# A change to a kernel

A Trainium2 kernel in Tile. Each change is traced through the code before it is run; then its result is given, and at the end why.

## The inputs

From the reference program:

~~~python
D_MODEL = 2048
BATCH = 1
SEQ = 512
DEPTH = 1
DEC_BATCH = 8
DEC_SEQ = 8
PAST_LEN = 1024
PAGE_SIZE = 128
N_RET_HEADS = 8
RET_DK = 128
RET_DV = 128
RET_CHUNK = 128
ROPE_BASE = 10000.0
N_DIFF_HEADS = 8
DIFF_D = 64
DIFF_DV = 2 * DIFF_D
Q_BLOCK = 128
N_BUCKETS = 32
MAX_EXACT = N_BUCKETS // 2
MAX_DISTANCE = 128
N_MEM = 256
N_XHEADS = 4
X_HEAD_DIM = 128
D_FF = -(-8 * D_MODEL // (3 * 256)) * 256
RMS_EPS = 1e-6
RET_W = N_RET_HEADS * RET_DV
DIFF_W = N_DIFF_HEADS * DIFF_DV
MIX_WIDTH = RET_W + DIFF_W
IN_COLS = (N_RET_HEADS * RET_DK, N_RET_HEADS * RET_DK, RET_W, RET_W,
           N_DIFF_HEADS * 2 * DIFF_D, N_DIFF_HEADS * 2 * DIFF_D, DIFF_W)
D_IN = sum(IN_COLS)
IN_SPLITS = tuple(int(v) for v in np.cumsum(IN_COLS)[:-1])
kernel_name = 'hymba_retention_diffattn_decoder_step'
~~~

The reference program's inputs, by name, type and shape:

~~~text
x_prompt: float32 [1, 512, 2048]
x_sample: float32 [8, 8, 2048]
cache_k: float32 [1, 80, 128, 8, 128]
cache_v: float32 [1, 80, 128, 8, 128]
state_ret: float32 [1, 8, 8, 128, 128]
cache_mem_k: float32 [1, 8, 256, 4, 128]
cache_mem_v: float32 [1, 8, 256, 4, 128]
page_table: int32 [8, 8]
mem_prompt: float32 [1, 256, 2048]
rel_bias: float32 [32, 8]
norm_pre_mix: float32 [1, 2048]
norm_post_mix: float32 [1, 2048]
norm_pre_x: float32 [1, 2048]
norm_post_x: float32 [1, 2048]
norm_pre_ffn: float32 [1, 2048]
norm_post_ffn: float32 [1, 2048]
norm_mem: float32 [1, 2048]
w_in: float32 [1, 2048, 7168]
w_out: float32 [1, 2048, 2048]
ret_gn: float32 [1, 1024]
diff_gn: float32 [1, 1024]
lam_q1: float32 [1, 64]
lam_k1: float32 [1, 64]
lam_q2: float32 [1, 64]
lam_k2: float32 [1, 64]
w_xq: float32 [1, 2048, 512]
w_xk: float32 [1, 2048, 512]
w_xv: float32 [1, 2048, 512]
w_xo: float32 [1, 512, 2048]
w_gate: float32 [1, 2048, 5632]
w_up: float32 [1, 2048, 5632]
w_down: float32 [1, 5632, 2048]
~~~

## The kernel

This version passes the check below. Parts that the changes do not touch are left out, as marked.

~~~python
import math
from contextlib import ExitStack
from types import SimpleNamespace
import numpy as np
import concourse.bacc as bacc
import concourse.bass as bass
import concourse.tile as tile
from concourse import mybir
from concourse._compat import with_exitstack
from concourse.bass_utils import run_bass_kernel_spmd
from concourse.masks import make_identity
F32 = mybir.dt.float32
F32R = mybir.dt.float32r
I32 = mybir.dt.int32
U32 = mybir.dt.uint32
AF = mybir.ActivationFunctionType
ALU = mybir.AluOpType
AX = mybir.AxisListType
PSUM = bass.MemoryType.PSUM
DRAM = bass.MemoryType.DRAM
P = 128
D = 2048
KT = D // P
TP, NB, TS = 512, 8, 8
NS = NB * TS
T = TP + NS
HN = T // 2
PAST = 1024
NPG = PAST // P
NPHYS = 80
NMEM = 256
XH = 4
DFF = 5632
FT = DFF // P
NFC = 5
EPS = 1e-6
LAM_INIT = 0.8 - 0.6 * math.exp(-0.3 * 0)
NEG = -1e30
BW = 640
GPM, GQM, GPX, GQX, GPF, GQF, GMEM, GRET, GDIF = 0, 16, 32, 48, 64, 80, 96, 112, 120
@with_exitstack
def step_kernel(ctx: ExitStack, tc: tile.TileContext, a: dict, o: dict):
    nc = tc.nc
    V, S, G, TE, SY = nc.vector, nc.scalar, nc.gpsimd, nc.tensor, nc.sync
    def act(out, in_, func, **kw):
        S.activation(out, in_, func, **kw)
    cp = ctx.enter_context(tc.tile_pool(name="cp", bufs=1))
    wp = ctx.enter_context(tc.tile_pool(name="wp", bufs=2))
    tg = ctx.enter_context(tc.tile_pool(name="tg", bufs=5))
    ap_ = ctx.enter_context(tc.tile_pool(name="acts", bufs=1))
    dp = ctx.enter_context(tc.tile_pool(name="dp", bufs=1, space=DRAM))
    ident = cp.tile([P, P], F32, name="ident")
    make_identity(nc, ident)
    ones = cp.tile([P, P], F32, name="ones")
    G.memset(ones, 1.0)
    epst = cp.tile([P, 1], F32, name="epst")
    G.memset(epst, EPS)
    gains = cp.tile([P, 128], F32, name="gains")
    SY.dma_start(gains, a["gains"])
    mixd = dp.tile([KT, P, T], F32, name="mixd")
    x1d = dp.tile([KT, P, T], F32, name="x1d")
    x2d = dp.tile([KT, P, T], F32, name="x2d")
    fd = dp.tile([FT, P, T], F32, name="fd")
    def bank(name):
        return pa.tile([P, 512], F32, tag="a", name=name)
    def t576(name):
        return tg.tile([P, T], F32, tag="t576", name=name)
    def halves(t):
        return t.rearrange("p (h n) -> p h n", h=2)
    def wraw(src, name, n=1024):
        raw = wp.tile([P, 1024], F32, tag="wraw", name=f"wr_{name}", bufs=3)
        SY.dma_start(raw[:, :n], src.rearrange("p a b -> p (a b)") if len(src.shape) == 3 else src)
        return raw[:, :n]
    def wsplit(raw, name, n=1024):
        hi = wp.tile([P, 1024], F32R, tag="whi", name=f"wh_{name}")[:, :n]
        act(hi, raw, AF.Copy)
        lo = wp.tile([P, 1024], F32R, tag="wlo", name=f"wl_{name}")[:, :n]
        V.tensor_tensor(lo, raw, hi.bitcast(F32), ALU.subtract)
        r = "p (k c) -> p k c"
        return hi.rearrange(r, c=P), lo.rearrange(r, c=P)
    def wload(src, name, n=1024):
        return wsplit(wraw(src, name, n), name, n)
    def split(hi, lo, src, gain=None):
        if gain is None:
            act(hi, src, AF.Copy)
            V.tensor_tensor(lo, src, hi.bitcast(F32), ALU.subtract)
        else:
            act(hi, src, AF.Copy, scale=gain)
            V.scalar_tensor_tensor(lo, src, gain, hi.bitcast(F32), ALU.mult, ALU.subtract)
    def xhalves(hi, lo):
        return (hi[:, :HN], lo[:, :HN]), (hi[:, HN:], lo[:, HN:])
    def mm3(outs, w, x, start, stop):
        whi, wlo = w
        for i, (ws, xi) in enumerate(((whi, 0), (whi, 1), (wlo, 0))):
            for po, h in outs:
                TE.matmul(po, ws, x[h][xi], start=start and i == 0, stop=stop and i == 2)
    def dpair(name):
        t = pd.tile([P, 2, 512], F32, tag="d", name=name)
        outs = [(t[:, 0, :HN], 0), (t[:, 1, :HN], 1)]
        return outs, [(t[:, :, :HN], halves)]
    def apair(name, bk=None):
        t0, t1 = (bk or bank)(name + "a"), (bk or bank)(name + "b")
        outs = [(t0[:, :HN], 0), (t1[:, :HN], 1)]
        return outs, [(t0[:, :HN], lambda t: t[:, :HN]), (t1[:, :HN], lambda t: t[:, HN:T])]
    def gemm_block(src, xs, evac, name, order=None):
        nk = len(xs)
        order = list(range(nk)) if order is None else order
        outs, parts = dpair(name)
        ws = None
        for i in range(nk):
            if i % 8 == 0:
                ws = wload(src[order[i] // 8], f"{name}_{i}")
            k = order[i]
            mm3(outs, (ws[0][:, k % 8, :], ws[1][:, k % 8, :]), xs[k], i == 0, i == nk - 1)
        evac(parts)
    def gemm_group(src, xs, evacs, name, order, prep, prs=None, pre=None, raw=None):
        nb = len(evacs)
        if prs is None:
# ... lines 119 to 134 left out
        for j in range(nb):
            evacs[j](prs[j][1] if raw is None else None)
    def raw_evac(dst, parts, eng=0):
        for i, (ps, vw) in enumerate(parts):
            if i % 2 < eng:
                V.tensor_copy(vw(dst), ps)
            else:
                act(vw(dst), ps, AF.Copy)
    def bcast_rstd(accs, out, n, width, tag, bk=None, dve=True):
        accs = accs if isinstance(accs, list) else [accs]
        bk = bk or bank
        cw = next(c for c in (128, 96, 64) if width % c == 0)
        nch = width // cw
        pr = bk(f"{tag}_pr")
        for i in range(nch):
            for j, acc in enumerate(accs):
                TE.matmul(
                    pr[:cw, i : i + 1],
                    acc[:, i * cw : (i + 1) * cw],
                    ones[:, 0:1],
                    start=j == 0,
                    stop=j == len(accs) - 1,
                )
        r = cp.tile([P, 8], F32, tag="rsm", name=f"{tag}_r", bufs=2)
        act(r[:cw, :nch], pr[:cw, :nch], AF.Sqrt, scale=1.0 / n, bias=epst[:cw])
        V.reciprocal(r[:cw, :nch], r[:cw, :nch])
        if dve:
            V.tensor_tensor(
                out[:cw].rearrange("p (c j) -> p c j", j=cw),
                ident[:cw, :cw].unsqueeze(1).to_broadcast([cw, nch, cw]),
                r[:cw, :nch].unsqueeze(2).to_broadcast([cw, nch, cw]),
                ALU.mult,
            )
        else:
            for i in range(nch):
                act(out[:cw, i * cw : (i + 1) * cw], ident[:cw, :cw], AF.Copy, scale=r[:cw, i : i + 1])
        nh = (width + 511) // 512
        w = width // nh
        pbs = [bk(f"{tag}_ps{i}") for i in range(nh)]
        for i in range(nh):
            TE.matmul(pbs[i][:, :w], ones[:cw], out[:cw, i * w : (i + 1) * w], start=True, stop=True)
        for i in range(nh):
            o_ = out[:, i * w : (i + 1) * w]
            if i == nh - 1 and dve:
                V.tensor_copy(o_, pbs[i][:, :w])
            else:
                act(o_, pbs[i][:, :w], AF.Copy)
    SL = [f"ac{i}" for i in range(32)] + [f"sx{i}" for i in range(24)]
    spool = {}
    def slot(i, name, dtype=F32):
        pool = ap_ if i < 32 else spool["s2"]
        return pool.tile([P, T], dtype, tag=SL[i], name=name)
    acts = [None] * KT
    def new_act(k, nm):
        hi, lo = slot(k, f"{nm}h{k}", F32R), slot(16 + k, f"{nm}l{k}", F32R)
        acts[k] = xhalves(hi, lo)
        return hi, lo
    NAT = list(range(KT))
    def opslot(op, st):
        return op * 8 + st
    O11, O2H, O2L, OAH, OAL, OBH, OBL = range(7)
    O21, OT2, OT1, OT3, OT4, O22 = range(1, 7)
    SO = [k for st in range(8) for k in (st, st + 8)]
    def hl(t):
        return t[:, :HN], t[:, HN:]
    def strassen_env(fp, fbank):
# ... lines 201 to 204 left out
        def w2(name):
            return fp.tile([P, 1024], F32, tag="wraw2", name=name, bufs=3)
        def mkpair(oh, ol, st, src, e0, e1):
            hi = slot(opslot(oh, st), f"oph{oh}_{st}", F32R)
            lo = slot(opslot(ol, st), f"opl{ol}_{st}", F32R)
            split(hi, lo, src)
            p = xhalves(hi, lo)
            ops[e0][st], ops[e1][st] = p
            return p
        def put_x(k, y, gain):
# ... lines 215 to 218 left out
            if k < 8:
# ... lines 220 to 222 left out
                p1 = hl(fp.tile([P, T], F32R, tag="b12", name=f"b12_{st}", bufs=2))
# ... lines 224 to 227 left out
        def build_t(st):
            b11, b12 = xgs[st][:, :HN], xgs[st][:, HN:]
            b21, b22 = xgs[st + 8][:, :HN], xgs[st + 8][:, HN:]
            ta = fp.tile([P, T], F32, tag="tt", name=f"ta{st}", bufs=2)
            tb = fp.tile([P, T], F32, tag="tt", name=f"tb{st}", bufs=2)
            V.tensor_tensor(ta[:, :HN], b12, b11, ALU.subtract)
            V.tensor_tensor(ta[:, HN:], b22, ta[:, :HN], ALU.subtract)
            V.tensor_tensor(tb[:, :HN], b22, b12, ALU.subtract)
            V.tensor_tensor(tb[:, HN:], b21, ta[:, HN:], ALU.subtract)
            mkpair(OAH, OAL, st, ta, OT1, OT2)
            mkpair(OBH, OBL, st, tb, OT3, OT4)
        def wsplit3(raw, name):
            i = wturn[0] % 3
            wturn[0] += 1
            if i < 2:
                return wsplit(raw, name)
            hi = fp.tile([P, 1024], F32R, tag="whi3", name=f"wh_{name}")
            act(hi, raw, AF.Copy)
            lo = fp.tile([P, 1024], F32R, tag="wlo3", name=f"wl_{name}")
            V.tensor_tensor(lo, raw, hi.bitcast(F32), ALU.subtract)
            r = "p (k c) -> p k c"
            return hi.rearrange(r, c=P), lo.rearrange(r, c=P)
        def strassen(b0, b1, nm):
            def raw2(name, src=None):
                t = w2(f"w2_{name}")
                if src is not None:
                    SY.dma_start(t, src.rearrange("p a b -> p (a b)"))
                return t
            X, Y, Z = fbank(f"X{nm}"), fbank(f"Y{nm}"), fbank(f"Z{nm}")
            def prod(bk, w, op, first):
                for st in range(8):
                    for i, (wx, xi) in enumerate(((0, 0), (0, 1), (1, 0))):
                        TE.matmul(
                            bk[:, :HN],
                            w[wx][:, st, :],
                            ops[op][st][xi],
                            start=first and st == 0 and i == 0,
                            stop=st == 7 and i == 2,
                            skip_group_check=True,
                        )
            def ctmp(name):
                return fp.tile([P, HN], F32, tag="ctmp", name=f"{name}{nm}", bufs=4)
# ... lines 270 to 299 left out
    with ExitStack() as pha:
        cA = pha.enter_context(tc.tile_pool(name="cA", bufs=1))
        rstd = cA.tile([P, T], F32, name="rstd")
        qd = dp.tile([8, P, T], F32, name="qd")
        gd = dp.tile([8, P, T], F32, name="gd")
        rawd = dp.tile([4, P, T], F32, name="rawd")
        kdec = cA.tile([P, 16], F32, name="kdec")
        bdm = cA.tile([NS, NB], F32, name="bdm")
        ph1 = pha.enter_context(ExitStack())
        spool["s2"] = ph1.enter_context(tc.tile_pool(name="s2a", bufs=1))
        fa = ph1.enter_context(tc.tile_pool(name="fa", bufs=1))
        pf1 = ph1.enter_context(tc.tile_pool(name="pf1", bufs=8, space=PSUM))
        def fb1(name):
            return pf1.tile([P, 512], F32, tag="f", name=name)
        e1 = strassen_env(fa, fb1)
        acc = fa.tile([P, T], F32, name="acc0")
        def prep_x(k):
            xk = t576(f"x{k}")
            SY.dma_start(xk, a["xT"][k])
            e1.put_x(k, xk, gains[:, GPM + k : GPM + k + 1])
            if k == 0:
                act(acc, xk, AF.Square)
            else:
                act(xk, xk, AF.Square)
                G.tensor_tensor(acc, acc, xk, ALU.add)
# ... lines 325 to 337 left out
        for st in range(8):
            e1.build_t(st)
        lamv = cA.tile([64, 4], F32, name="lamv")
        SY.dma_start(lamv, a["lam"])
        lamp = cA.tile([64, 2], F32, name="lamp")
# ... lines 343 to 345 left out
        lame = cA.tile([P, 2], F32, name="lame")
        act(lame, lps[:, :2], AF.Exp)
        ncoef = cA.tile([P, 2], F32, name="ncoef")
# ... lines 349 to 351 left out
        dgn = cA.tile([P, 8], F32, name="dgn")
# ... lines 353 to 357 left out
        io = cA.tile([P, 1], I32, name="io")
        G.iota(io, pattern=[[0, 1]], base=0, channel_multiplier=2)
        iof = cA.tile([P, 2], F32, name="iof")
# ... lines 361 to 363 left out
        for g in range(2):
            ix = cA.tile([P, NB * NPG], U32, name=f"idx{g}")
            V.tensor_scalar(ix, ptf, 256.0, iof[:, g : g + 1], ALU.mult, ALU.add)
            idx.append(ix)
        rb33 = cA.tile([33, 8], F32, name="rb33")
# ... lines 369 to 372 left out
        biasd = [dp.tile([P, BW], F32, name=f"biasd{h}") for h in range(8)]
        br8d = dp.tile([8, BW], F32, name="br8d")
        def prep_bias():
            row = e1.w2("brow")[:8, :BW]
            p0, p1 = fb1("bp0"), fb1("bp1")
            TE.matmul(p0[:8], rb33, ohp[:, :512], start=True, stop=True)
            TE.matmul(p1[:8, : BW - 512], rb33, ohp[:, 512:], start=True, stop=True)
            act(row[:, :512], p0[:8], AF.Copy)
            act(row[:, 512:], p1[:8, : BW - 512], AF.Copy)
            SY.dma_start(br8d, row)
            for h in range(8):
                SY.dma_start(biasd[h], br8d[h : h + 1, :].to_broadcast([P, BW]))
        rb4 = cA.tile([P, 8], F32, name="rb4")
        SY.dma_start(rb4, a["rel_bias4"])
        msel = cA.tile([P, 2, 32], F32, name="msel")
        SY.dma_start(msel, a["msel"])
        newm = cA.tile([P, 16], F32, name="newm")
# ... lines 390 to 392 left out
        selc = cA.tile([P, 64], F32, name="selc")
# ... lines 394 to 396 left out
        def gate_out(h, t):
            V.tensor_tensor(t, t, rstd, ALU.mult)
            act(t, t, AF.Silu)
            S.dma_start(gd[h], t)
        def fin_in(b, t):
            h = b % 8
            if b >= 48 or 40 <= b < 48:
                V.tensor_tensor(t, t, rstd, ALU.mult)
                S.dma_start(o["vT" if b >= 48 else "kT"][h], t)
            elif b >= 32:
                V.scalar_tensor_tensor(t, t, 0.125, rstd, ALU.mult, ALU.mult)
                S.dma_start(qd[h], t)
            elif b >= 24:
                gate_out(h, t)
            else:
                S.dma_start(rawd[3], t)
        units = [(32 + h, 40 + h) for h in range(8)] + [(48 + 2 * i, 49 + 2 * i) for i in range(4)]
        units += [(25, 26), (27, 28), (29, 30), (31, 1)]
        for n, (b0, b1) in enumerate(units):
            steps = e1.strassen(a["w_in"][b0], a["w_in"][b1], f"in{n}")
            next(steps)
            if n == 0:
                bcast_rstd(acc, rstd, D, T, "rs0", fb1, dve=False)
                gate_out(0, inr[3])
            ts = next(steps)
            if n == 1:
                prep_bias()
# ... lines 424 to 426 left out
        pctx = ctx.enter_context(ExitStack())
        pd = pctx.enter_context(tc.tile_pool(name="pd", bufs=2, space=PSUM))
        pa = pctx.enter_context(tc.tile_pool(name="pa", bufs=3, space=PSUM))
        pu_ = pctx.enter_context(tc.tile_pool(name="pu", bufs=1, space=PSUM))
        tA = pha.enter_context(tc.tile_pool(name="tA", bufs=2))
        def t512(name):
            return tA.tile([P, 512], F32, tag="t512", name=name, bufs=8)
        def small(name, w=2):
            return tA.tile([P, 8], F32, tag="small", name=name, bufs=8)[:, :w]
        def kvt(name, w=1024):
            return tA.tile([P, 1024], F32, tag="kv", name=name, bufs=4)[:, :w]
        for st in range(8):
            t = t576(f"xh{st}")
            SY.dma_start(t[:, :HN], a["xT"][st][:, HN:])
            p1 = hl(slot(opslot(OAH, st), f"xh{st}", F32R))
# ... lines 442 to 448 left out
        msb = [None, None]
        def evac_mul(dst, parts, src):
            for ps, vw in parts:
                V.tensor_tensor(vw(dst), ps, vw(src), ALU.mult)
        def prep_samples(g):
            qbd[g] = tA.tile([P, NB * 128 + 16], F32, tag="qbd", name=f"qbd{g}", bufs=1)
            G.memset(qbd[g], 0.0)
            kts[g] = tA.tile([P, 4, NS], F32, tag="kts", name=f"kts{g}", bufs=1)
            vts[g] = tA.tile([NS, 4, P], F32, tag="vts", name=f"vts{g}", bufs=1)
            msb[g] = tA.tile([P, 4, NS], F32, tag="msb", name=f"msb{g}", bufs=1)
            qv = qbd[g][:, 16:].rearrange("p (b h c) -> p b h c", b=NB, h=4)
            pvs = sbank(f"vns{g}")
            for hh in range(4):
                h = 4 * g + hh
                qs = tA.tile([P, 2, NS], F32, tag="qs", name=f"qs{h}", bufs=2)
# ... lines 464 to 471 left out
        def load_bias(h):
            tb = t512(f"tb{h}")
            d = biasd[h]
            SY.dma_start(tb, bass.AP(tensor=d.tensor, offset=d.offset + 127, ap=[[BW - 1, P], [1, 512]]))
            return tb
        def prep_sample_bias(g):
            near = tA.tile([P, 512], F32, tag="near", name=f"near{g}", bufs=1)
            wt = tA.tile([P, 128], F32, tag="wt", name=f"wt{g}", bufs=1)
            G.memset(wt, NEG)
            p0, p1 = bank(f"sb0_{g}"), bank(f"sb1_{g}")
            for i in range(2):
                ohs = kvt(f"ohs{g}_{i}", 520)
                SY.dma_start(ohs, a["oh_s"][i])
                lt = tA.tile([P, 4, 32], F32, tag="lt", name=f"lt{g}_{i}", bufs=1)
# ... lines 486 to 501 left out
            return near, wt
        def norm_rows(on, src, ss):
            act(ss, ss, AF.Sqrt, scale=1.0 / P, bias=epst)
            V.reciprocal(ss, ss)
            V.tensor_tensor(
                on.rearrange("p (c v) -> p c v", c=4),
                src.rearrange("p (c v) -> p c v", c=4),
                ss.unsqueeze(2).to_broadcast([P, 4, P]),
                ALU.mult,
            )
        def to_cols(on, nm):
            pt = bank(f"nt_{nm}")
            for i in range(4):
                TE.transpose(pt[:, i * P : (i + 1) * P], on[:, i * P : (i + 1) * P], ident)
            return pt
        def norm_store(on, ss, dst, gcol, nm):
            norm_rows(on, on, ss)
            pt = to_cols(on, nm)
            om = t512(f"om_{nm}")
            act(om, pt, AF.Copy, scale=gcol)
            S.dma_start(dst, om)
        def diff_prompt(h):
            q, k, v = (tA.tile([P, TP], F32, tag=f"p{c}", name=f"p{c}{h}", bufs=1) for c in "qkv")
# ... lines 525 to 529 left out
            pv = bank(f"vn{h}")
            for i in range(4):
                TE.transpose(pv[:, i * P : (i + 1) * P], v[:, i * P : (i + 1) * P], ident)
            vn = t512(f"vn{h}")
            V.tensor_copy(vn, pv)
            on = t512(f"on{h}")
            ss = small(f"ss{h}", 4)
            for qb in range(4):
                nk = P * (qb + 1)
                mx, nmx, sm, cf = (small(f"{n}{h}_{qb}") for n in ("mx", "nm", "sm", "cf"))
                pr = []
                for m in range(2):
                    ps = bank(f"s{h}_{qb}_{m}")
                    rows = slice(64 * m, 64 * m + 64)
                    TE.matmul(ps[:, :nk], q[rows, qb * P : (qb + 1) * P], k[rows, :nk], start=True, stop=True)
                    st = t512(f"p{h}_{qb}_{m}")
                    V.tensor_tensor_reduce(
                        st[:, :nk], ps[:, :nk], tb[:, 512 - nk :], 1.0, -3e38, ALU.add, ALU.max, mx[:, m : m + 1]
# ... lines 548 to 560 left out
                pt = bank(f"at{h}_{qb}")
                for i in range(qb + 1):
                    TE.transpose(pt[:, i * P : (i + 1) * P], pr[0][:, i * P : (i + 1) * P], ident)
                at = t512(f"at{h}_{qb}")
                act(at[:, :nk], pt[:, :nk], AF.Copy)
                po = bank(f"po{h}_{qb}")
                for i in range(qb + 1):
                    TE.matmul(
                        po[:, :P], at[:, i * P : (i + 1) * P], vn[:, i * P : (i + 1) * P], start=i == 0, stop=i == qb
                    )
                V.tensor_copy(on[:, qb * P : (qb + 1) * P], po[:, :P])
                sq = tA.tile([P, P], F32, tag="ssq", name=f"sq{h}_{qb}", bufs=1)
                act(sq, po[:, :P], AF.Square, accum_out=ss[:, qb : qb + 1])
            norm_store(on, ss, mixd[8 + h][:, :TP], dgn[:, h : h + 1], f"d{h}")
        def kv_load(src, b, g, c, name):
            t = kvt(name).rearrange("p (j n) -> p j n", j=2)
            for j in range(2):
                pg = b * NPG + 2 * c + j
                G.indirect_dma_start(
                    t[:, j, :], None, src, bass.IndirectOffsetOnAxis(ap=idx[g][:, pg : pg + 1], axis=0)
                )
            return t
        def sbank(name):
            return pu_.tile([P, 512], F32, tag="u", name=name)
        def ssmall(name, w=2):
            return tA.tile([P, 8], F32, tag="smallu", name=name, bufs=8)[:, :w]
        def sample_pair(b0, g):
            nm = f"u{g}_{b0}"
            near, wt = sbias[g]
            pr = tA.tile([P, PAST + NS], F32, tag="sp", name=f"p{nm}", bufs=1)
            mx = ssmall(f"mx{nm}", 3)
            def qcols(bb, hh):
                c0 = ((b0 + bb) * 4 + hh) * 32 + 16 * (1 - bb)
                return qbd[g][:, c0 : c0 + 32]
# ... lines 595 to 633 left out
            nmx, sm, cs = ssmall(f"nm{nm}", 1), ssmall(f"sm{nm}", 1), tA.tile([P, 64], F32, tag="cs", name=f"cs{nm}")
# ... lines 635 to 643 left out
            at = tA.tile([P, 9 * 64 + 24], F32, tag="sat", name=f"at{nm}", bufs=1)
# ... lines 645 to 671 left out
            sq = tA.tile([P, P], F32, tag="ssq2", name=f"sq{nm}", bufs=1)
# ... lines 673 to 677 left out
            ob = tA.tile([P, 2, P], F32, tag="ob", name=f"ob{nm}", bufs=1)
# ... lines 679 to 697 left out
        def prep_ret():
            rt = tA.tile([P, 2 * T], F32, name="rot", bufs=1)
            rot[0], rot[1] = rt[:, :T], rt[:, T:]
            SY.dma_start(rot[0], a["rotc"])
            SY.dma_start(rot[1], a["rots"])
            V.tensor_tensor(rot[0], rot[0], rstd, ALU.mult)
            V.tensor_tensor(rot[1], rot[1], rstd, ALU.mult)
        def ev_rot(dst, nm):
            def f(parts):
                t1 = t576(f"rt_{nm}")
                for ps, vw in parts:
                    V.tensor_tensor(vw(dst), ps, vw(rot[0]), ALU.mult)
                    V.tensor_tensor(vw(t1)[0:64], ps[64:128], vw(rot[1])[64:128], ALU.mult)
                    V.tensor_tensor(vw(t1)[64:128], ps[0:64], vw(rot[1])[0:64], ALU.mult)
                G.tensor_tensor(dst, dst, t1, ALU.add)
            return f
        def ret_dense(h):
            q = tA.tile([P, T], F32, tag="q", name=f"rq{h}")
            k = tA.tile([P, T], F32, tag="k", name=f"rk{h}")
            v = tA.tile([P, T], F32, tag="v", name=f"rv{h}", bufs=1)
            def loaded(i, nm):
                t = t576(nm)
                SY.dma_start(t, rawd[i])
                return [(t, lambda x: x)]
            if h == 0:
                ev_rot(q, "q0")(loaded(0, "lq0"))
                ev_rot(k, "k0")(loaded(1, "lk0"))
                evac_mul(v, loaded(2, "lv0"), rstd)
                return q, k, v
            if h == 1:
                ev_rot(q, "q1")(loaded(3, "lq1"))
            else:
                gemm_block(a["w_in"][h], acts, ev_rot(q, f"q{h}"), f"rq{h}")
            gemm_block(a["w_in"][8 + h], acts, ev_rot(k, f"k{h}"), f"rk{h}", NAT if h > 1 else NAT[8:] + NAT[:8])
            gemm_block(a["w_in"][16 + h], acts, lambda parts: evac_mul(v, parts, rstd), f"rv{h}")
            return q, k, v
        def ret_head(h, q, k, v):
            gam = 1.0 - 2.0 ** (-5.0 - h)
            cd, g8 = gam**128, gam**8
            rc = tA.tile([P, 384], F32, tag="rc", name=f"rc{h}")
            SY.dma_start(rc, a["retc"][h])
            s0 = tA.tile([P, NB, P], F32, tag="s0", name=f"s0_{h}", bufs=1)
            SY.dma_start(s0, a["state"][h])
            pk, pv = bank(f"rkn{h}"), bank(f"rvn{h}")
            for i in range(4):
                TE.transpose(pk[:, i * P : (i + 1) * P], k[:, i * P : (i + 1) * P], ident)
                TE.transpose(pv[:, i * P : (i + 1) * P], v[:, i * P : (i + 1) * P], ident)
            kn, vn = t512(f"rkn{h}"), t512(f"rvn{h}")
            V.tensor_scalar(kn, pk, kdec[:, h : h + 1], None, ALU.mult)
            act(vn, pv, AF.Copy)
            pss = bank(f"rsn{h}")
            TE.transpose(pss[:NS, 0:P], k[:, TP:], ident)
            TE.transpose(pss[:NS, P : 2 * P], v[:, TP:], ident)
            TE.matmul(pss[:NS, 256:320], k[:, TP:], q[:, TP:], start=True, stop=True)
            kns = tA.tile([NS, P], F32, tag="kns", name=f"kns{h}", bufs=1)
            vns = tA.tile([NS, P], F32, tag="vns", name=f"vns{h}", bufs=1)
            V.tensor_scalar(kns, pss[:NS, 0:P], kdec[:NS, 8 + h : 9 + h], None, ALU.mult)
            V.tensor_copy(vns, pss[:NS, P : 2 * P])
            scs = tA.tile([NS, NS], F32, tag="scs", name=f"scs{h}", bufs=1)
            V.tensor_tensor(scs, pss[:NS, 256:320], rc[:NS, 256:320], ALU.mult)
            pc = bank(f"rsc{h}")
            for i in range(4):
                cs = slice(i * P, (i + 1) * P)
                TE.matmul(pc[:, cs], k[:, cs], q[:, cs], start=True, stop=True)
            sc = t512(f"rsc{h}")
            V.tensor_tensor(
                sc.rearrange("p (c j) -> p c j", c=4),
                pc.rearrange("p (c j) -> p c j", c=4),
                rc[:, 0:128].unsqueeze(1).to_broadcast([P, 4, P]),
                ALU.mult,
            )
            qd = t576(f"qd{h}")
            G.tensor_tensor(
                qd[:, :TP].rearrange("p (c j) -> p c j", c=4),
                q[:, :TP].rearrange("p (c j) -> p c j", c=4),
                rc[:, 128:256].unsqueeze(1).to_broadcast([P, 4, P]),
                ALU.mult,
            )
            G.tensor_tensor(qd[:, TP:], q[:, TP:], rc[:, 320:384], ALU.mult)
            pst = bank(f"rst{h}")
            for i in range(4):
                cs = slice(i * P, (i + 1) * P)
                TE.matmul(pst[:, cs], kn[:, cs], vn[:, cs], start=True, stop=True)
            st = t512(f"rst{h}")
            V.tensor_copy(st[:, 0:P], pst[:, 0:P])
            for i in range(1, 4):
                V.scalar_tensor_tensor(
                    st[:, i * P : (i + 1) * P],
                    st[:, (i - 1) * P : i * P],
                    cd,
                    pst[:, i * P : (i + 1) * P],
                    ALU.mult,
                    ALU.add,
                )
            S.dma_start(o["retp"][h], st[:, 3 * P :])
            po = bank(f"ro{h}")
            for i in range(4):
                cs = slice(i * P, (i + 1) * P)
                TE.matmul(po[:, cs], sc[:, cs], vn[:, cs], start=True, stop=i == 0)
                if i > 0:
                    TE.matmul(po[:, cs], qd[:, cs], st[:, (i - 1) * P : i * P], start=False, stop=True)
            ss = small(f"rss{h}", 4)
            on = t512(f"ron{h}")
            for i in range(4):
                sq = tA.tile([P, P], F32, tag="ssq", name=f"rsq{h}_{i}", bufs=1)
                act(sq, po[:, i * P : (i + 1) * P], AF.Square, accum_out=ss[:, i : i + 1])
            norm_rows(on, po, ss)
            gcol = gains[:, GRET + h : GRET + h + 1]
            pt = to_cols(on, f"r{h}")
            om = tA.tile([P, T], F32, tag="om", name=f"rom{h}", bufs=1)
            act(om[:, :TP], pt, AF.Copy, scale=gcol)
            pos = bank(f"ros{h}")
            TE.matmul(pos[:, :NS], vns, scs, start=True, stop=False)
            for b in range(NB):
                TE.matmul(
                    pos[:, 8 * b : 8 * b + 8],
                    s0[:, b, :],
                    qd[:, TP + 8 * b : TP + 8 * b + 8],
# ... lines 816 to 818 left out
            sq = tA.tile([P, P], F32, tag="ssq", name=f"rsqs{h}", bufs=1)
            act(sq[:, :NS], pos[:, :NS], AF.Square)
            rs = tA.tile([P, NS], F32, tag="rs64", name=f"rs64_{h}", bufs=1)
            bcast_rstd(sq[:, :NS], rs, P, NS, f"hr{h}")
            V.scalar_tensor_tensor(om[:, TP:], pos[:, :NS], gcol, rs, ALU.mult, ALU.mult)
            vbd = tA.tile([NS, NB, P], F32, tag="vbd", name=f"vbd{h}", bufs=1)
            V.tensor_tensor(
# ... lines 826 to 830 left out
            for i in range(2):
                pu = bank(f"ru{h}_{i}")
                TE.matmul(pu, kns, vbd[:, 4 * i : 4 * i + 4, :], start=True, stop=True)
                s0v = s0[:, 4 * i : 4 * i + 4, :].rearrange("p b v -> p (b v)")
                V.scalar_tensor_tensor(s0v, s0v, g8, pu, ALU.mult, ALU.add)
            S.dma_start(o["rets"][h], s0)
            return om
        def ret_gate(h, om):
            gt = t576(f"rg{h}")
            SY.dma_start(gt, gd[h])
            V.tensor_tensor(gt, gt, om, ALU.mult)
            if h == 7:
                hi, lo = new_act(7, "mx")
                split(hi, lo, gt)
            else:
                S.dma_start(mixd[h], gt)
# ... lines 847 to 849 left out
        for h in range(8):
# ... lines 851 to 855 left out
            sample_pair(2 * (h % 4), h // 4)
            om = ret_head(h, *r)
            ret_gate(h, om)
    bctx = ctx.enter_context(ExitStack())
    m0 = ctx.enter_context(ExitStack())
    m0p = m0.enter_context(tc.tile_pool(name="m0", bufs=1))
    yctx = ExitStack()
    yp = yctx.enter_context(tc.tile_pool(name="yp", bufs=1))
    korder = list(range(8, 16)) + list(range(8))
    def prep_mix(k):
        if k == 7:
            return
        m = t576(f"mx{k}")
        SY.dma_start(m, mixd[k])
        hi, lo = new_act(k, "mx")
        split(hi, lo, m)
    def post_evac(dst, acc, g0):
        def mk(j):
            def f(parts):
                y = dst(j)
                sq = acc if j == 0 else t576(f"psq{g0}_{j}")
                for ps, vw in parts:
                    act(vw(sq), ps, AF.Square)
                for ps, vw in parts:
                    act(vw(y), ps, AF.Copy, scale=gains[:, g0 + j : g0 + j + 1])
                if j > 0:
                    (V if j == KT - 1 else G).tensor_tensor(acc, acc, sq, ALU.add)
            return f
        return mk
    acc1 = yp.tile([P, T], F32, name="acc1")
    acc2 = m0p.tile([P, T], F32, name="acc2")
    rsb = yp.tile([P, T], F32, name="rsb")
    xr = [yp.tile([P, T], F32, tag=f"xr{k}", name=f"xr{k}") for k in range(KT)]
    mk = post_evac(lambda j: xr[j], acc1, GQM)
    gemm_group(a["w_out_g"], acts, [mk(j) for j in range(2)], "wo0", korder, prep_mix)
    mp = yctx.enter_context(tc.tile_pool(name="mp", bufs=1))
    macc = mp.tile([P, NMEM], F32, name="macc")
    mrs = mp.tile([P, NMEM], F32, name="mrs")
    mact = []
    def prep_mem():
        for k in range(KT):
            mt = t576(f"mt{k}")
            SY.dma_start(mt[:, :NMEM], a["memT"][k])
            mhl = mp.tile([P, 2, NMEM], F32R, name=f"mhl{k}")
            split(mhl[:, 0, :], mhl[:, 1, :], mt[:, :NMEM], gains[:, GMEM + k : GMEM + k + 1])
            mact.append(((mhl[:, 0, :], mhl[:, 1, :]),))
            if k == 0:
                act(macc, mt[:, :NMEM], AF.Square)
            else:
                act(mt[:, NMEM : 2 * NMEM], mt[:, :NMEM], AF.Square)
                G.tensor_tensor(macc, macc, mt[:, NMEM : 2 * NMEM], ALU.add)
    mkT, mvn = [], []
    def mem_block(j):
        po = pd.tile([P, 2, 512], F32, tag="d", name=f"mem{j}")[:, 0, :NMEM]
# ... lines 910 to 914 left out
        t = m0p.tile([P, NMEM], F32, tag=f"mk{j}" if j < 4 else "mvt", name=f"mkv{j}")
# ... lines 916 to 919 left out
        else:
# ... lines 921 to 923 left out
            vn = m0p.tile([P, NMEM], F32, name=f"mvn{j}")
# ... lines 925 to 933 left out
    bcast_rstd(acc1, rsb, D, T, "rsb1")
    def add_dram(y, src, direct):
        if direct:
            t = t576("xk")
            SY.dma_start(t, src)
            V.tensor_tensor(y, y, t, ALU.add)
        else:
            G.dma_start(y, src, accum_op=ALU.add)
# ... lines 942 to 954 left out
    rsx = m0p.tile([P, T], F32, name="rsx")
    xqs = m0p.tile([P, XH, NS + 24], F32, name="xqs")
    G.memset(xqs[:, :, NS:], 0.0)
    xq = [None] * XH
    u0 = pu_.tile([P, 512], F32, tag="u", name="xq_u")
# ... lines 960 to 969 left out
    def ev_xq_raw(h):
        def f(_):
            V.tensor_tensor(xq[h], xq[h], rsx, ALU.mult)
            V.tensor_copy(xqs[:, h, :NS], xq[h][:, TP:])
        return f
# ... lines 975 to 987 left out
    def cl(name):
        i = cti[0]
        cti[0] += 1
        if i < KT:
            return yp.tile([P, T], F32, tag=f"xr{i}", name=name)[:, :512]
        return slot(ctl[i % len(ctl)], name)[:, :512]
    def ct(name):
        i = ctl[(cti[1] + 16) % len(ctl)]
        cti[1] += 1
        return slot(i, name)[:, :512]
# ... lines 998 to 1003 left out
    xos = m0p.tile([P, XH, NS], F32, name="xos")
    SC = 128.0**-0.5
    def small2(name, w):
        return m0p.tile([P, 8], F32, tag="sm2", name=name, bufs=8)[:, :w]
    def softmax_rows(ps, pr, n, nm):
        nmx, sm = small2(f"m{nm}", n), small2(f"z{nm}", n)
        V.tensor_reduce(nmx, ps, AX.X, ALU.max, negate=True)
        V.tensor_scalar(nmx, nmx, SC, None, ALU.mult)
        for j in range(n):
            act(pr[j], ps[:, j, :], AF.Exp, scale=SC, bias=nmx[:, j : j + 1], accum_out=sm[:, j : j + 1])
        V.reciprocal(sm, sm)
        return sm
    def cross_sample(b0):
        nm = f"s{b0}"
# ... lines 1018 to 1030 left out
        ps = pu_.tile([P, 512], F32, tag="u", name=f"xss{b0}")
# ... lines 1032 to 1045 left out
        pt = bank(f"yt{b0}")
# ... lines 1047 to 1050 left out
        po = bank(f"yo{b0}")
# ... lines 1052 to 1071 left out
    def cross_prompt(h):
        ps = pd.tile([P, 2, 512], F32, tag="d", name=f"xs{h}")
        for qb in range(4):
# ... lines 1075 to 1084 left out
        pt = [bank(f"xt{h}_{k}") for k in range(2)]
# ... lines 1086 to 1099 left out
        po = bank(f"xo{h}")
# ... lines 1101 to 1115 left out
    dsq = m0p.tile([P, 1], F32, name="dsq")
# ... lines 1117 to 1121 left out
    spool["s2"] = ctx.enter_context(tc.tile_pool(name="s2", bufs=1))
    fp = ctx.enter_context(tc.tile_pool(name="fp", bufs=1))
    acc3 = fp.tile([P, T], F32, name="acc3")
    acc4 = fp.tile([P, T], F32, name="acc4")
    rsf = fp.tile([P, T], F32, name="rsf")
    def w2(name):
        return fp.tile([P, 1024], F32, tag="wraw2", name=name, bufs=3)
    yslot = {}
    free = [opslot(op, 7) for op in range(7)] + [opslot(op, 6) for op in range(7)]
    for st in range(6, -1, -1):
# ... lines 1132 to 1134 left out
    def ydst(j):
        yx[j] = slot(yslot[j], f"yx{j}") if j in yslot else w2(f"yx{j}")[:, :T]
        return yx[j]
    mk = post_evac(ydst, acc3, GQX)
    for j in range(KT):
        outs, parts = dpair(f"xo_{j}")
# ... lines 1141 to 1147 left out
    pf = ctx.enter_context(tc.tile_pool(name="pf", bufs=8, space=PSUM))
    def fbank(name):
        return pf.tile([P, 512], F32, tag="f", name=name)
    bcast_rstd(acc3, rsf, D, T, "rsb2", fbank)
    e2 = strassen_env(fp, fbank)
    def prep_b2(k):
        ym = yx[k]
        y = t576(f"ym2_{k}")
        V.tensor_tensor(y, ym, rsf, ALU.mult)
        add_dram(y, x1d[k], k in (0, 8))
        e2.put_x(k, y, gains[:, GPF + k : GPF + k + 1])
        S.dma_start(x2d[k], y)
        if k == 0:
            act(acc4, y, AF.Square)
        else:
            act(ym, y, AF.Square)
            G.tensor_tensor(acc4, acc4, ym, ALU.add)
# ... lines 1165 to 1167 left out
    def ev_gate(i):
        def f(_):
            V.tensor_tensor(gut[2 * i], gut[2 * i], rsf, ALU.mult)
            act(gut[2 * i], gut[2 * i], AF.Silu)
        return f
    def ev_up(i):
        def f(_):
            u = gut[2 * i + 1]
            V.tensor_tensor(u, u, rsf, ALU.mult)
            V.tensor_tensor(u, u, gut[2 * i], ALU.mult)
            S.dma_start(fd[i], u)
        return f
# ... lines 1180 to 1189 left out
    for st in range(8):
# ... lines 1191 to 1210 left out
    ORD = [O11, OAH, OAL, OBH, OBL, O2H, O2L]
# ... lines 1212 to 1216 left out
    def load_f(c, n):
        fs = []
        for i in range(n):
            t = t576(f"f{c}_{i}")
            SY.dma_start(t, fd[c * 8 + i])
            hi = slot(fsl[c % 2][2 * i], f"fh{c}_{i}", F32R)
            lo = slot(fsl[c % 2][2 * i + 1], f"fl{c}_{i}", F32R)
            split(hi, lo, t)
            fs.append((hi, lo))
        return fs
# ... lines 1227 to 1251 left out
    SPL = 320
    cols = [slice(0, SPL), slice(SPL, T)]
    held = iter(sfree[:16])
    def w2r(name):
        return fp.tile([P, 1024], F32R, tag="wraw2", name=name, bufs=3)
    def last_w(l):
# ... lines 1258 to 1269 left out
        elif l == 1:
            hi, lo = w2r("wh_dl1"), fp.tile([P, 1024], F32R, tag="wlo3", name="wl_dl1")
        elif l == 7:
            hi = fp.tile([P, 1024], F32R, tag="whi3", name="wh_dl7")
            lo = None
        else:
            hi = wp.tile([P, 1024], F32R, tag="whi", name=f"wh_dl{l}")
            lo = wp.tile([P, 1024], F32R, tag="wlo", name=f"wl_dl{l}")
# ... lines 1278 to 1289 left out
    def final_norm(h):
        hs = cols[h]
        n = hs.stop - hs.start
        bcast_rstd([accy[:, hs], accb[:, hs]], rsy[:, hs], D, n, f"rsy{h}", fbank)
        for k in range(KT):
            y = ys[k][:, hs]
            V.scalar_tensor_tensor(y, y, gains[:, GQF + k : GQF + k + 1], rsy[:, hs], ALU.mult, ALU.mult)
            (V if k % 4 == 3 else G).tensor_tensor(y, y, x2[k][:, hs], ALU.add)
            (SY if k % 2 else S).dma_start(o["yT"][k][:, hs], y)
# ... lines 1299 to 1324 left out
    pos = np.concatenate([np.arange(TP)] + [PAST + np.arange(TS)] * NB).astype(f4)
# ... lines 1326 to 1330 left out
    sc = 128.0**-0.5
    i = np.arange(128)
    rc = np.zeros((8, 128, 384), np.float64)
# ... lines 1334 to 1340 left out
        same = (j // 8)[None, :] == (j // 8)[:, None]
# ... lines 1342 to 1348 left out
    def bucket(n):
        n = np.maximum(n, 0)
        nf = np.maximum(n, 1).astype(f4)
        lrg = 16 + (np.log(nf / f4(16)) / f4(math.log(8)) * f4(16)).astype(np.int32)
        return np.where(n < 16, n, np.minimum(lrg, 31))
# ... lines 1354 to 1381 left out
def _wblocks(w, rows=8):
    k, n = w.shape
    return np.ascontiguousarray(
        w.reshape(k // (rows * P), rows, P, n // P, P).transpose(3, 0, 2, 1, 4)
    )
def _wgroup(ws, order):
    w = np.stack([v.reshape(KT, P, P)[order] for v in ws])
    nb = len(ws)
    return np.ascontiguousarray(
        w.reshape(nb, KT // 2, 2, P, P).transpose(1, 3, 0, 2, 4).reshape(KT // 2, P, nb * 2, P)
    )
def kernel(**inp):
    n = {k: np.asarray(v) for k, v in inp.items()}
    perm = np.concatenate([np.arange(0, 128, 2), np.arange(1, 128, 2)])
    A = {}
# ... lines 1397 to 1400 left out
    for nm in ("norm_pre_mix", "norm_post_mix", "norm_pre_x", "norm_post_x", "norm_pre_ffn", "norm_post_ffn", "norm_mem"):
# ... lines 1402 to 1408 left out
    A["rel_bias4"] = np.tile(n["rel_bias"], (4, 1))
    w = n["w_in"][0]
    pc = np.arange(w.shape[1])
# ... lines 1412 to 1456 left out
    aps = {k: nc.dram_tensor(k, v.shape, mybir.dt.from_np(v.dtype), kind="ExternalInput").ap() for k, v in A.items()}
    ops = {k: nc.dram_tensor("o_" + k, s, F32, kind="ExternalOutput").ap() for k, s in outs.items()}
# ... lines 1459 to 1461 left out
    R = {k: np.asarray(res["o_" + k]) for k in outs}
# ... lines 1463 to 1467 left out
    rs = R["rets"][:, inv].transpose(2, 0, 1, 3)
# ... lines 1469 to 1483 left out
~~~

## The check

Each version is built for the chip and then run in the instruction-level simulator with its race detector on. The run must end, and the outputs must be finite and agree with the reference within bounds. A version can fail by a data race, a semaphore race, a deadlock, NaN or inf, wrong values, a read of memory that it has not written, or a refusal by the build. The simulator fills memory that was never written with NaN and refuses most reads of bytes that still belong to an earlier tile. Tile gives a tile its slot at its first write; tiles of one tag take their slots in the order in which the code first writes them, while other ready work may be reordered; a deadlock over slots is found when the kernel is built.

## Change 1, to the kernel above

~~~diff
--- before.py
+++ after.py
@@ -424,13 +424,34 @@
             for b, t in zip((b0, b1), ts):
                 fin_in(b, t)
         ph1.close()
-        pctx = ctx.enter_context(ExitStack())
-        pd = pctx.enter_context(tc.tile_pool(name="pd", bufs=2, space=PSUM))
-        pa = pctx.enter_context(tc.tile_pool(name="pa", bufs=3, space=PSUM))
-        pu_ = pctx.enter_context(tc.tile_pool(name="pu", bufs=1, space=PSUM))
+        pda = pha.enter_context(tc.tile_pool(name="pda", bufs=3, space=PSUM))
+        paa = pha.enter_context(tc.tile_pool(name="paa", bufs=3, space=PSUM))
+        pua = pha.enter_context(tc.tile_pool(name="pua", bufs=1, space=PSUM))
+        pra = pha.enter_context(tc.tile_pool(name="pra", bufs=1, space=PSUM))
+        def bank_a(name):
+            return paa.tile([P, 512], F32, tag="a", name=name)
+        def rbank(name):
+            return pra.tile([P, 512], F32, tag="r", name=name)
+        def half_block(src, xs, evac, name, order=NAT):
+            ps = [None, None]
+            ws = []
+            for c in range(2):
+                ws = wload(src[order[8 * c] // 8], f"{name}_{c}")
+                for h in range(2):
+                    if c == 0:
+                        ps[h] = pda.tile([P, 512], F32, tag="d", name=f"{name}_{h}")
+                    for i in range(8):
+                        k = order[8 * c + i]
+                        w = (ws[0][:, k % 8, :], ws[1][:, k % 8, :])
+                        mm3([(ps[h][:, :HN], h)], w, xs[k], c == 0 and i == 0, c == 1 and i == 7)
+            evac([(ps[0][:, :HN], lambda t: t[:, :HN]), (ps[1][:, :HN], lambda t: t[:, HN:T])])
         tA = pha.enter_context(tc.tile_pool(name="tA", bufs=2))
         def t512(name):
-            return tA.tile([P, 512], F32, tag="t512", name=name, bufs=8)
+            return tA.tile([P, 512], F32, tag="t512", name=name, bufs=6)
+        def r512(name):
+            return tA.tile([P, 512], F32, tag="r512", name=name, bufs=4)
+        def rsmall(name, w=2):
+            return tA.tile([P, 8], F32, tag="smallr", name=name, bufs=2)[:, :w]
         def small(name, w=2):
             return tA.tile([P, 8], F32, tag="small", name=name, bufs=8)[:, :w]
         def kvt(name, w=1024):
@@ -478,7 +499,7 @@
             near = tA.tile([P, 512], F32, tag="near", name=f"near{g}", bufs=1)
             wt = tA.tile([P, 128], F32, tag="wt", name=f"wt{g}", bufs=1)
             G.memset(wt, NEG)
-            p0, p1 = bank(f"sb0_{g}"), bank(f"sb1_{g}")
+            p0, p1 = bank_a(f"sb0_{g}"), bank_a(f"sb1_{g}")
             for i in range(2):
                 ohs = kvt(f"ohs{g}_{i}", 520)
                 SY.dma_start(ohs, a["oh_s"][i])
@@ -509,8 +530,8 @@
                 ss.unsqueeze(2).to_broadcast([P, 4, P]),
                 ALU.mult,
             )
-        def to_cols(on, nm):
-            pt = bank(f"nt_{nm}")
+        def to_cols(on, nm, bk=None):
+            pt = (bk or bank_a)(f"nt_{nm}")
             for i in range(4):
                 TE.transpose(pt[:, i * P : (i + 1) * P], on[:, i * P : (i + 1) * P], ident)
             return pt
@@ -527,7 +548,7 @@
             SY.dma_start(v, o["vT"][h][:, :TP])
             g, hh = h // 4, h % 4
             tb = load_bias(h)
-            pv = bank(f"vn{h}")
+            pv = bank_a(f"vn{h}")
             for i in range(4):
                 TE.transpose(pv[:, i * P : (i + 1) * P], v[:, i * P : (i + 1) * P], ident)
             vn = t512(f"vn{h}")
@@ -539,7 +560,7 @@
                 mx, nmx, sm, cf = (small(f"{n}{h}_{qb}") for n in ("mx", "nm", "sm", "cf"))
                 pr = []
                 for m in range(2):
-                    ps = bank(f"s{h}_{qb}_{m}")
+                    ps = bank_a(f"s{h}_{qb}_{m}")
                     rows = slice(64 * m, 64 * m + 64)
                     TE.matmul(ps[:, :nk], q[rows, qb * P : (qb + 1) * P], k[rows, :nk], start=True, stop=True)
                     st = t512(f"p{h}_{qb}_{m}")
@@ -558,12 +579,12 @@
                 V.scalar_tensor_tensor(
                     pr[0][:, :nk], pr[1][:, :nk], cf[:, 1:2], pr[0][:, :nk], ALU.mult, ALU.add
                 )
-                pt = bank(f"at{h}_{qb}")
+                pt = bank_a(f"at{h}_{qb}")
                 for i in range(qb + 1):
                     TE.transpose(pt[:, i * P : (i + 1) * P], pr[0][:, i * P : (i + 1) * P], ident)
                 at = t512(f"at{h}_{qb}")
                 act(at[:, :nk], pt[:, :nk], AF.Copy)
-                po = bank(f"po{h}_{qb}")
+                po = bank_a(f"po{h}_{qb}")
                 for i in range(qb + 1):
                     TE.matmul(
                         po[:, :P], at[:, i * P : (i + 1) * P], vn[:, i * P : (i + 1) * P], start=i == 0, stop=i == qb
@@ -581,7 +602,7 @@
                 )
             return t
         def sbank(name):
-            return pu_.tile([P, 512], F32, tag="u", name=name)
+            return pua.tile([P, 512], F32, tag="u", name=name)
         def ssmall(name, w=2):
             return tA.tile([P, 8], F32, tag="smallu", name=name, bufs=8)[:, :w]
         def sample_pair(b0, g):
@@ -727,25 +748,25 @@
             if h == 1:
                 ev_rot(q, "q1")(loaded(3, "lq1"))
             else:
-                gemm_block(a["w_in"][h], acts, ev_rot(q, f"q{h}"), f"rq{h}")
-            gemm_block(a["w_in"][8 + h], acts, ev_rot(k, f"k{h}"), f"rk{h}", NAT if h > 1 else NAT[8:] + NAT[:8])
-            gemm_block(a["w_in"][16 + h], acts, lambda parts: evac_mul(v, parts, rstd), f"rv{h}")
+                half_block(a["w_in"][h], acts, ev_rot(q, f"q{h}"), f"rq{h}")
+            half_block(a["w_in"][8 + h], acts, ev_rot(k, f"k{h}"), f"rk{h}", NAT if h > 1 else NAT[8:] + NAT[:8])
+            half_block(a["w_in"][16 + h], acts, lambda parts: evac_mul(v, parts, rstd), f"rv{h}")
             return q, k, v
         def ret_head(h, q, k, v):
             gam = 1.0 - 2.0 ** (-5.0 - h)
             cd, g8 = gam**128, gam**8
-            rc = tA.tile([P, 384], F32, tag="rc", name=f"rc{h}")
+            rc = tA.tile([P, 384], F32, tag="rc", name=f"rc{h}", bufs=1)
             SY.dma_start(rc, a["retc"][h])
             s0 = tA.tile([P, NB, P], F32, tag="s0", name=f"s0_{h}", bufs=1)
             SY.dma_start(s0, a["state"][h])
-            pk, pv = bank(f"rkn{h}"), bank(f"rvn{h}")
+            pk, pv = rbank(f"rkn{h}"), rbank(f"rvn{h}")
             for i in range(4):
                 TE.transpose(pk[:, i * P : (i + 1) * P], k[:, i * P : (i + 1) * P], ident)
                 TE.transpose(pv[:, i * P : (i + 1) * P], v[:, i * P : (i + 1) * P], ident)
-            kn, vn = t512(f"rkn{h}"), t512(f"rvn{h}")
+            kn, vn = r512(f"rkn{h}"), r512(f"rvn{h}")
             V.tensor_scalar(kn, pk, kdec[:, h : h + 1], None, ALU.mult)
             act(vn, pv, AF.Copy)
-            pss = bank(f"rsn{h}")
+            pss = rbank(f"rsn{h}")
             TE.transpose(pss[:NS, 0:P], k[:, TP:], ident)
             TE.transpose(pss[:NS, P : 2 * P], v[:, TP:], ident)
             TE.matmul(pss[:NS, 256:320], k[:, TP:], q[:, TP:], start=True, stop=True)
@@ -755,11 +776,11 @@
             V.tensor_copy(vns, pss[:NS, P : 2 * P])
             scs = tA.tile([NS, NS], F32, tag="scs", name=f"scs{h}", bufs=1)
             V.tensor_tensor(scs, pss[:NS, 256:320], rc[:NS, 256:320], ALU.mult)
-            pc = bank(f"rsc{h}")
+            pc = rbank(f"rsc{h}")
             for i in range(4):
                 cs = slice(i * P, (i + 1) * P)
                 TE.matmul(pc[:, cs], k[:, cs], q[:, cs], start=True, stop=True)
-            sc = t512(f"rsc{h}")
+            sc = r512(f"rsc{h}")
             V.tensor_tensor(
                 sc.rearrange("p (c j) -> p c j", c=4),
                 pc.rearrange("p (c j) -> p c j", c=4),
@@ -774,11 +795,11 @@
                 ALU.mult,
             )
             G.tensor_tensor(qd[:, TP:], q[:, TP:], rc[:, 320:384], ALU.mult)
-            pst = bank(f"rst{h}")
+            pst = rbank(f"rst{h}")
             for i in range(4):
                 cs = slice(i * P, (i + 1) * P)
                 TE.matmul(pst[:, cs], kn[:, cs], vn[:, cs], start=True, stop=True)
-            st = t512(f"rst{h}")
+            st = r512(f"rst{h}")
             V.tensor_copy(st[:, 0:P], pst[:, 0:P])
             for i in range(1, 4):
                 V.scalar_tensor_tensor(
@@ -790,23 +811,23 @@
                     ALU.add,
                 )
             S.dma_start(o["retp"][h], st[:, 3 * P :])
-            po = bank(f"ro{h}")
+            po = rbank(f"ro{h}")
             for i in range(4):
                 cs = slice(i * P, (i + 1) * P)
                 TE.matmul(po[:, cs], sc[:, cs], vn[:, cs], start=True, stop=i == 0)
                 if i > 0:
                     TE.matmul(po[:, cs], qd[:, cs], st[:, (i - 1) * P : i * P], start=False, stop=True)
-            ss = small(f"rss{h}", 4)
-            on = t512(f"ron{h}")
+            ss = rsmall(f"rss{h}", 4)
+            on = r512(f"ron{h}")
             for i in range(4):
-                sq = tA.tile([P, P], F32, tag="ssq", name=f"rsq{h}_{i}", bufs=1)
+                sq = tA.tile([P, P], F32, tag="ssqr", name=f"rsq{h}_{i}", bufs=1)
                 act(sq, po[:, i * P : (i + 1) * P], AF.Square, accum_out=ss[:, i : i + 1])
             norm_rows(on, po, ss)
             gcol = gains[:, GRET + h : GRET + h + 1]
-            pt = to_cols(on, f"r{h}")
-            om = tA.tile([P, T], F32, tag="om", name=f"rom{h}", bufs=1)
+            pt = to_cols(on, f"r{h}", rbank)
+            om = t576(f"rom{h}")
             act(om[:, :TP], pt, AF.Copy, scale=gcol)
-            pos = bank(f"ros{h}")
+            pos = rbank(f"ros{h}")
             TE.matmul(pos[:, :NS], vns, scs, start=True, stop=False)
             for b in range(NB):
                 TE.matmul(
@@ -816,10 +837,10 @@
                     start=False,
                     stop=b == NB - 1,
                 )
-            sq = tA.tile([P, P], F32, tag="ssq", name=f"rsqs{h}", bufs=1)
+            sq = tA.tile([P, P], F32, tag="ssqr", name=f"rsqs{h}", bufs=1)
             act(sq[:, :NS], pos[:, :NS], AF.Square)
             rs = tA.tile([P, NS], F32, tag="rs64", name=f"rs64_{h}", bufs=1)
-            bcast_rstd(sq[:, :NS], rs, P, NS, f"hr{h}")
+            bcast_rstd(sq[:, :NS], rs, P, NS, f"hr{h}", rbank)
             V.scalar_tensor_tensor(om[:, TP:], pos[:, :NS], gcol, rs, ALU.mult, ALU.mult)
             vbd = tA.tile([NS, NB, P], F32, tag="vbd", name=f"vbd{h}", bufs=1)
             V.tensor_tensor(
@@ -829,7 +850,7 @@
                 ALU.mult,
             )
             for i in range(2):
-                pu = bank(f"ru{h}_{i}")
+                pu = rbank(f"ru{h}_{i}")
                 TE.matmul(pu, kns, vbd[:, 4 * i : 4 * i + 4, :], start=True, stop=True)
                 s0v = s0[:, 4 * i : 4 * i + 4, :].rearrange("p b v -> p (b v)")
                 V.scalar_tensor_tensor(s0v, s0v, g8, pu, ALU.mult, ALU.add)
@@ -856,6 +877,10 @@
             sample_pair(2 * (h % 4), h // 4)
             om = ret_head(h, *r)
             ret_gate(h, om)
+    pctx = ctx.enter_context(ExitStack())
+    pd = pctx.enter_context(tc.tile_pool(name="pd", bufs=2, space=PSUM))
+    pa = pctx.enter_context(tc.tile_pool(name="pa", bufs=3, space=PSUM))
+    pu_ = pctx.enter_context(tc.tile_pool(name="pu", bufs=1, space=PSUM))
     bctx = ctx.enter_context(ExitStack())
     m0 = ctx.enter_context(ExitStack())
     m0p = m0.enter_context(tc.tile_pool(name="m0", bufs=1))
~~~

### Trace

1. The diff, hunk by hunk.
 - PSUM pools `pd`/`pa`/`pu_` leave their place after `ph1.close()`. In their place come `pda` (3), `paa` (3), `pua` (1) and `pra` (1). New helpers: `bank_a`, `rbank` (tag "r"), `half_block`, `r512` (4), `rsmall` (2). `t512` goes from 8 to 6 slots.
 - `prep_sample_bias`, `to_cols` and `diff_prompt` use `bank_a`; `to_cols` gains `bk`.
 - `sbank` uses `pua`.
 - `ret_dense`: `gemm_block` becomes `half_block`.
 - `ret_head`: every PSUM tile goes through `rbank`; SBUF tiles go to `r512`, `rsmall` and "ssqr"; `rc` gets one slot; `om` moves to "t576"; `bcast_rstd` is given `rbank`.
 - `pd`/`pa`/`pu_` are opened after the `pha` block.

2. PSUM count. `[P, 512]` F32 is 2048 bytes per partition, one bank. 3 + 3 + 1 + 1 = 8 banks, the number that the Trainium skill's PSUM page gives per partition. `ph1.close()` frees the eight of `pf1` first, and the later pools (2×2 + 3 + 1 = 8) open after `pha` ends. It fits exactly. It also fixes that tag "r" has one slot: `pra` has `bufs=1` and `rbank` passes no override.

3. SBUF change per partition: `r512` +8192, `t512` −4096, "ssqr" +512, "smallr" +64, `rc` −1536, "om" −2304. The net is +832 bytes before padding. Growth is small, and the total cannot be formed from the printed lines.

4. `half_block` by hand. c = 0: `wload(src[order[0] // 8])`; for h = 0, `ps[0]` is created, k runs 0 to 7, and start is true only at i = 0 of the first product. For h = 1, `ps[1]` has its own bank and its own start. c = 1: the second weight block is loaded, k runs 8 to 15, and stop is true at i = 7. Each bank holds one group of 2·8·3 = 48 matmuls with one start, so no group's start clears the other's bits. With `NAT[8:] + NAT[:8]`, `order[0] // 8` = 1 and `k % 8` still indexes the right weights. The evacuation views are the column halves `[:HN]` and `[HN:T]`, as the matmuls filled them. `wload`'s two "whi" and two "wlo" slots cover one block per c. Values agree with `gemm_block`.

5. Slots of `t512` in `diff_prompt`: `tb`, `vn`, `on`, two `st` and one `at` make 6. Does a seventh have to be live with them? `norm_store` creates `om` after the last `po` has consumed `at`, and the score tiles end at their transposes, so one frees. Some lines of `diff_prompt` are left out; the visible ones fit in 6.

6. Slots of `r512`: `kn`, `vn`, `sc`, `st`, then `on` as the fifth. `kn` is last read by the `pst` matmuls, before `on` exists, and `pst` does not wait on `on`. `rsmall` is taken once per head. These tags can move on.

7. Now tag "r", one slot, in write order. `pk, pv = rbank(f"rkn{h}"), rbank(f"rvn{h}")`, with transposes written pk0, pv0, pk1, pv1 and so on. Can pv0 block pk1? `pv`'s first write waits for `pk`'s release, which needs pk0 to pk3 and `V.tensor_scalar(kn, pk, ...)`. None of those reads anything from `pv`, and other ready work may be reordered past the waiting pv0. There is no data cycle here; whether the scheduler really passes it is not the deciding point, in view of step 9.

8. The next tiles: `pv` ends at `act(vn, pv, AF.Copy)`. `pss` ends at the `scs` product, `pc` at `sc`, `pst` at the last `scalar_tensor_tensor` into `st`. `po` ends at `norm_rows(on, po, ss)`, whose input `ss` comes from the squares of `po` itself; `to_cols` then takes the slot for `pt`, freed by `act(om[:, :TP], pt, ...)`. Each tile's last reader needs no later "r" tile. This stretch proceeds in single file.

9. Then `pos = rbank(f"ros{h}")`, filled by `TE.matmul(pos[:, :NS], vns, scs, ...)` and the eight state matmuls. Its readers are two: `act(sq[:, :NS], pos[:, :NS], AF.Square)` and, after the norm, `V.scalar_tensor_tensor(om[:, TP:], pos[:, :NS], gcol, rs, ...)`. Between them stands `bcast_rstd(sq[:, :NS], rs, P, NS, f"hr{h}", rbank)`. Does that call take an "r" slot while `pos` still needs its own?
 With width 64: `cw` = 64, `nch` = 1, `nh` = 1. `pr = bk(f"{tag}_pr")` is an `rbank` tile, first written by `TE.matmul(pr[:cw, i : i + 1], ...)`. Then `pbs = [bk(f"{tag}_ps{i}") ...]` is another, and `V.tensor_copy(o_, pbs[i][:, :w])` writes `rs`.

10. The chain at h = 0: the `pr` matmul needs the only slot of "r". That slot belongs to `pos` until all accessors of `pos` are done, the `scalar_tensor_tensor` included. That instruction reads `rs`. `rs` is written by the copy from `pbs[0]`; `pbs[0]` is the product of `ones` with `out`, which is `ident` scaled by `r`; `r` is the Sqrt and reciprocal of `pr`. So `pr` waits for `pos` to be released and `pos` waits for a value derived from `pr`. Unlike step 7, these are true data dependences, so no reordering opens the cycle.

11. Could another slot serve? The old code passed no `bk`, so `pr` and `pbs` came from `bank`, three slots of "a", where `pos` took one and left two. The new call names `rbank`, and `bk = bk or bank` keeps it. The left-out lines of `ret_head` near this point are shown by the diff context: the end of the matmul call (`stop=b == NB - 1`) and the `vbd` product. Neither copies `pos` away.

12. Remaining places. `om` on "t576" with five slots lives alongside `gt` and the rotation temporaries of the next head, and its last reader is the multiply in `ret_gate`. `pu` for i = 0 and 1 each end at `scalar_tensor_tensor` on `s0v`. Engines and memories are legal: no GpSimd operand lies in PSUM. `bank` would read `pa` before it is bound if a left-out phase A line used it; no printed line does.

13. Weighing: steps 2 to 6, 8 and 12 close. Step 10 is a cycle over one PSUM slot, met in the first `ret_head`, on every schedule. Since a deadlock over slots is found at build, it comes before any simulated access. The forecast is a deadlock between `pos` and `hr0_pr` for tag "r".

Verdict before the run: it deadlocks (chance of passing: 3 in 100).

### Result

The version deadlocked.

~~~text
DeadlockException: Deadlock detected!
Tile s0_1_5923 (needed by I-5924, InstDMACopy from kernel.py::761) is waiting for a slot of tag 's0' of pool 'tA' (bufs=1); all of that tag's slots are held by s0_0_5151.
Tile rc2_6804 (needed by I-6805, InstDMACopy from kernel.py::759) is waiting for a slot of tag 'rc' of pool 'tA' (bufs=1); all of that tag's slots are held by rc1_5921.
Tile hr0_pr_5239 (needed by I-5240, InstMatmult from kernel.py::151) is waiting for a slot of tag 'r' of pool 'pra' (bufs=1); all of that tag's slots are held by ros0_5226.
Tile wh_rv2_0_6275 (needed by I-6276, InstActivation from kernel.py::46) is waiting for a slot of tag 'whi' of pool 'wp' (bufs=2); all of that tag's slots are held by wh_rk2_0_6157, wh_rk2_1_6213.
Tile wr_rq3_1_6976 (needed by I-6977, InstDMACopy from kernel.py::72) is waiting for a slot of tag 'wraw' of pool 'wp' (bufs=3); all of that tag's slots are held by wr_rq3_0_6920, wr_rv2_0_6273, wr_rv2_1_6329.
Tile rk2_1_6186 (needed by I-6187, InstMatmult from kernel.py::96) is waiting for a slot of tag 'd' of pool 'pda' (bufs=3); all of that tag's slots are held by rk2_0_6161, rq2_0_6043, rq2_1_6068.
If the tiles on a line above must be live at the same time, raise bufs= for their tag or give some of them another tag.
  line 1484, in kernel: with tile.TileContext(nc, schedule_with_timeline_sim=True) as tc:
~~~

## Trying a fix

Steps 9 and 10 found this fault: hr0_pr_5239, I-5240, waits for the one slot of tag 'r', held by ros0_5226. The repair must end the reads of `pos` before `bcast_rstd`; `om[:, TP:]` can hold its values without new space.

~~~diff
--- before.py
+++ after.py
@@ -840,7 +840,8 @@
             sq = tA.tile([P, P], F32, tag="ssqr", name=f"rsqs{h}", bufs=1)
             act(sq[:, :NS], pos[:, :NS], AF.Square)
+            V.tensor_copy(om[:, TP:], pos[:, :NS])
             rs = tA.tile([P, NS], F32, tag="rs64", name=f"rs64_{h}", bufs=1)
             bcast_rstd(sq[:, :NS], rs, P, NS, f"hr{h}", rbank)
-            V.scalar_tensor_tensor(om[:, TP:], pos[:, :NS], gcol, rs, ALU.mult, ALU.mult)
+            V.scalar_tensor_tensor(om[:, TP:], om[:, TP:], gcol, rs, ALU.mult, ALU.mult)
             vbd = tA.tile([NS, NB, P], F32, tag="vbd", name=f"vbd{h}", bufs=1)
             V.tensor_tensor(
~~~

`pos` now ends at the square and the copy, neither of which needs a later "r" tile. Then `pr` ends at the Sqrt, `hr0_ps0` at the copy into `rs`, and each `pu` at its state update. The copy takes no new space and keeps the fp32 values, and the product works in place. The other waits in the message follow from head 0. The remaining risk is a fault in left-out lines or a later head that the deadlock hid. Chance of passing: 88 in 100.

The patched version passed the check.

The run confirms that the patched version builds and passes the check; it was not run on a chip. The patch cures the fault: `pos` gives its slot back before `hr0_pr` is written. The try's "must" is too strict: taking the helper's tiles from another tag, such as that of `bank_a`, would also break this cycle, though that was not run. It gives up no part of the change, at the price of one more VectorE instruction per head. The forecast's statement that the other waits "follow from head 0" is borne out only as far as the build now finishes.

## Why change 1 failed

The deciding rule is that a tile keeps its slot until its last access, so a tile that the caller already holds when it calls a helper, with a reader that needs the helper's result, must not share a one-slot tag with that helper's tiles. It comes from the code's `bufs=1` and from the message. Before the change the call passed no `bk`, so `pr` and `pbs` came from `bank`, tag "a", whose three slots left two beside `pos`.

On a chip. The build stops while the instructions are being ordered, so no program exists and nothing reaches a chip.

The trace in hindsight. The trace's forecast was right, and by the true cause; steps 9 and 10 decided it, and they hold.

Two statements are false. Step 5 says that "the score tiles end at their transposes": only `pr[0]` is transposed, and the last printed reader of `pr[1]` is the `scalar_tensor_tensor` before it. Its count of slots is unchanged. Step 11 says that the left-out lines near this point "are shown by the diff context". Recounted, three argument lines of the `vbd` product are not printed. The cycle does not rest on them, as that product follows the `scalar_tensor_tensor` in the code.

The 8 banks, the +832 bytes and the 48 matmuls per bank hold on a recount. The six live `t512` tiles of step 5 rest partly on left-out lines of `diff_prompt`; the patched version's pass shows that six slots suffice.

The failing build settles step 7's doubt for head 0: it got as far as `ros0`, so `pk` and `pv` did pass through the single slot. The patched version's pass settles it for the later heads.

To carry over. When a change moves a helper's tiles into another tag, count the tiles of that tag that the caller holds and that have a reader which needs the helper's result. If they fill all its slots, here one, the build deadlocks.
